# A change to a kernel

A Trainium2 kernel in raw Bass. Each change is traced through the code before it is run; then its result is given, and at the end why.

## The inputs

From the reference program:

~~~python
D_MODEL = 1024
BATCH = 1
SEQ = 512
DEPTH = 2
N_EVEN = (DEPTH + 1) // 2
N_ODD = DEPTH // 2
MLA_HEADS = 8
MLA_Q_RANK = 384
MLA_KV_RANK = 256
MLA_NOPE = 64
MLA_ROPE = 32
MLA_V = 64
MLA_QK = MLA_NOPE + MLA_ROPE
Q_BLOCK = 128
RET_HEADS = 8
RET_DK = 64
RET_DV = 64
RET_CHUNK = 128
RET_DECAY_BASE = 5.0
GLA_HEADS = 4
GLA_DK = 128
GLA_DV = 256
GLA_GATE_RANK = 16
GLA_TAU = 16.0
GLA_CHUNK = 64
D_FF = 2816
CONV_W = 3
ROPE_THETA = 10000.0
EPS = 1e-6
EVEN_SPLIT = (MLA_Q_RANK, MLA_KV_RANK, MLA_ROPE,
              RET_HEADS * RET_DK, RET_HEADS * RET_DK, RET_HEADS * RET_DV, RET_HEADS * RET_DV)
EVEN_IN = MLA_Q_RANK + MLA_KV_RANK + MLA_ROPE + 2 * RET_HEADS * RET_DK + 2 * RET_HEADS * RET_DV
EVEN_OUT = MLA_HEADS * MLA_V + RET_HEADS * RET_DV
ODD_SPLIT = (GLA_HEADS * GLA_DK, GLA_HEADS * GLA_DK, GLA_HEADS * GLA_DV, GLA_HEADS * GLA_DV,
             GLA_GATE_RANK, GLA_GATE_RANK)
ODD_OUT = GLA_HEADS * GLA_DV
D_MIX = D_MODEL
FOX_HEADS = 8
N_GROUPS = 4
def setup_inputs(seed=0):
    out = dict(first_inputs(seed))
    for name, value in second_inputs(seed + 1).items():
        if name != "x":
            out[name + "_2"] = value
    return out
def setup_inputs(seed=0):
    import zlib
    import numpy as np
    out = dict(_drawn_inputs(seed))
    spreads = {}
    factors = {'mla_q_norm': 8.0,
     'mla_kv_norm': 8.0,
     'mla_q_head_norm': 8.0,
     'mla_k_head_norm': 8.0,
     'ret_out_norm': 13.175,
     'gla_b_gate_fwd': 2.996,
     'gla_b_gate_bwd': 3.142,
     'gla_out_norm': 12.255,
     'ffn_conv_b': 2.75,
     's5_a_re_2': 64.0,
     's5_a_im_2': 31.928,
     's5_log_dt_2': 36.304,
     's5_b_re_2': 45.888,
     's5_b_im_2': 49.872,
     's5_c_re_2': 48.296,
     's5_c_im_2': 51.496,
     's5_b_glu_2': 200.0,
     'mlstm_conv_b_2': 48.455,
     'mlstm_i_bias_2': 64.0,
     'moe_b_group_2': 27.109,
     'moe_b_expert_2': 27.149,
     'ffn_norm': 4.205}
    for name, (base, spread) in spreads.items():
        noise = np.random.default_rng([zlib.crc32(name.encode()), seed]).standard_normal(out[name].shape)
        drawn = base * np.exp(spread * noise) if base else spread * noise
        out[name] = jnp.asarray(drawn.astype(out[name].dtype))
    for name, factor in factors.items():
        out[name] = (out[name] * factor).astype(out[name].dtype)
    return out
~~~

## The kernel

This version passes the check below. Parts that the changes do not touch are left out, as marked.

~~~python
from contextlib import ExitStack
import numpy as np
import concourse.bass as bass
from concourse import mybir
ALU = mybir.AluOpType
ACT = mybir.ActivationFunctionType
F32 = mybir.dt.float32
F16 = mybir.dt.float16
U32 = mybir.dt.uint32
I32 = mybir.dt.int32
AX = mybir.AxisListType.X
MUL, ADD, SUB, MAX, MIN = ALU.mult, ALU.add, ALU.subtract, ALU.max, ALU.min
S = 512
D = 1024
KT = 8
FF = 22
# ... lines 17 to 24 left out
ALPHA = 4.0 ** 0.25
# ... lines 26 to 69 left out
    def up(self, *event):
        self.n += 1
        self.at[event] = self.n
        return self.sem, 1
    def dma(self, *event):
        self.n += 16
        self.at[event] = self.n
        return self.sem, 16
    def mark(self, *event):
        self.at[event] = self.n
    def past(self, *event):
        return self.sem, self.at[event]
    def now(self):
        return self.sem, self.n
class Count(Sig):
    def past(self, *event):
        return self.sem, 0
# ... lines 87 to 94 left out
    def wait_ge(self, sem, value):
        if self.seen.get(id(sem), 0) < value:
            self.seen[id(sem)] = value
            self.e.wait_ge(sem, value)
# ... lines 99 to 106 left out
class Kernel:
    def __init__(self, nc, ins, out, ctx):
        self.nc, self.ins, self.out, self.ctx = nc, ins, out, ctx
        self.sems, self.sigs, self.kind = {}, {}, Count
        self.X = self.sb("X", [128, KT, S])
        self.T = self.sb("T", [128, NT, S])
        self.AS = self.sb("AS", [128, 2 * KT, S], F16)
        self.raw = self.sb("raw", [128, 2, SLOT])
        self.WS = self.sb("WS", [128, 2, 2, SLOT], F16)
        self.junk = self.sb("junk", [128, 1024], F16)
        self.cols = self.sb("cols", [128, NCOL])
        self.csts = self.sb("csts", [128, NCST])
# ... lines 119 to 125 stand in the diff
        self.wide8 = self.wide.rearrange("p (t s) -> p t s", t=8)
        self.as_hi = [self.AS[:, i, :] for i in range(KT)]
        self.as_lo = [self.AS[:, KT + i, :] for i in range(KT)]
        self.rows_d = [nc.dram_tensor(f"moe_x{i}", (S, D), F32, kind="Internal").ap() for i in range(2)]
        self.gate_d = nc.dram_tensor("mlstm_gates", (16, S), F32, kind="Internal").ap()
        self.out_d = [nc.dram_tensor(f"moe_y{i}", (16 * 128, D), F32, kind="Internal").ap() for i in range(2)]
    def sb(self, name, shape, dt=F32):
        return self.ctx.enter_context(self.nc.sbuf_tensor(name, shape, dt))
    def s(self, name):
        if name not in self.sigs:
            if name not in self.sems:
                self.sems[name] = self.ctx.enter_context(self.nc.semaphore(name))
            self.sigs[name] = self.kind(self.sems[name])
        return self.sigs[name]
# ... lines 140 to 146 left out
    def col(self, name, i=0, p0=0, p1=128, n=1):
        a = COL[name][0] + i
        return self.cols[p0:p1, a:a + n]
    def cst(self, name, p=128, a=0, n=None):
        c, w = CST[name]
        n = w if n is None else n
        return self.csts[0:p, c + a:c + a + n]
# ... lines 154 to 165 left out
    def weights(self, i):
# ... lines 167 to 205 left out
    e.tensor_scalar(ti, ti, -0.5, 130 + 63.5 + log2n / 2, MUL, ADD).then_inc(*sig.up("half", *event))
# ... lines 207 to 326 left out
def pe_warm(k, e, out, n):
    for _ in range(n):
        e.matmul(out, k.cst("ones"), k.cst("ones"), start=True, stop=True, skip_group_check=True)
# ... lines 330 to 335 left out
    e.activation(out, src, ACT.Ln, scale=1.0 / n, bias=eps).then_inc(*sig.up("ln", *event))
    w.wait_ge(*sig.now())
    e.activation(out, out, ACT.Exp, scale=-0.5).then_inc(*sig.up(*event))
def act_root(e, x, n, eps, sig, *event):
    e.activation(x, x, ACT.Sqrt, scale=1.0 / n, bias=eps).then_inc(*sig.up("root", *event))
# ... lines 341 to 374 left out
    e.tensor_reduce(sm[:, 288:289], sm[:, 256:256 + n], AX, ADD).then_inc(*v.up("sum", tag))
# ... lines 376 to 461 left out
    e.activation(t1, t1, ACT.Exp, scale=-1.0).then_inc(*sig.up("exp", *event))
    w.wait_ge(*sig.now())
    e.activation(t1, t1, ACT.Ln, bias=1.0).then_inc(*sig.up(*event))
# ... lines 465 to 545 left out
def even0_pe(k, e, w):
    m, p, a, v, g = even0_tiles(k), k.s("pe_even0"), k.s("act_even0"), k.s("dve_even0"), k.s("pool_even0")
    PB = k.PB
# ... lines 549 to 642 left out
    def turned(what, j):
# ... lines 644 to 739 left out
def even0_act(k, e, w):
    m, p, a, v, g = even0_tiles(k), k.s("pe_even0"), k.s("act_even0"), k.s("dve_even0"), k.s("pool_even0")
    PB, H = k.PB, k.h
# ... lines 743 to 745 left out
    def normed(i):
        w.wait_ge(*k.s("dve_setup").past("gain"))
        w.wait_ge(*v.past("h", "norm", i))
        e.activation(k.as_hi[i], m.h0[i], ACT.Identity, scale=k.sc[:, 64:65]).then_inc(*a.up("hi", "norm", i))
# ... lines 750 to 786 left out
        e.activation(cos, cos, ACT.Sin, scale=-1.0, bias=k.col("halfpi")).then_inc(*a.up("cos", what))
# ... lines 788 to 845 left out
    def turned(what, j, g):
# ... lines 847 to 854 left out
    def prob(n, u):
# ... lines 856 to 860 left out
        e.activation(m.prob[u][n % 3], PB[MLA_SCORE[n % 2][u]][:, :], ACT.Exp, scale=-1.0, bias=m.low[u][n % 2],
                     accum_out=m.den[u][n % 2]).then_inc(*a.up("prob", n, u))
# ... lines 863 to 929 left out
        e.scalar_tensor_tensor(sin, tmp, -c, sin, MUL, ADD).then_inc(*v.up("rest", what, i))
    w.wait_ge(*v.now())
    e.tensor_scalar(sin, sin, PI_IN, -PI_IN, MIN, MAX).then_inc(*v.up("angle", what))
def even0_dve(k, e, w):
    m, p, a, v, g = even0_tiles(k), k.s("pe_even0"), k.s("act_even0"), k.s("dve_even0"), k.s("pool_even0")
    PB, H = k.PB, k.h
    act = k.normed_parts("even0", 0)
    def normed(i):
        e.scalar_tensor_tensor(m.h0[i], k.x[i], k.col("mix_even", i), m.tmp[2], MUL, MUL).then_inc(*v.up("h", "norm", i))
# ... lines 939 to 995 left out
    for out, name, scale, rest in ((m.qcol, "qhn", -MLA_SCALE, -MLA_SCALE), (m.kcol, "khn", 1.0, 1.0)):
# ... lines 997 to 999 left out
    e.tensor_copy(m.flat, m.ri).then_inc(*v.up("rel", 0))
    w.wait_ge(*v.now())
    e.tensor_scalar(m.flatn, m.flat, -1.0, 0.0, MUL, MAX).then_inc(*v.up("rel", 1))
    e.tensor_scalar(m.flat, m.flat, 0.0, None, MAX).then_inc(*v.up("rel", 2))
# ... lines 1004 to 1032 left out
    def weigh(s, u):
        h, j = 2 * (s // 4) + u, s % 4
        w.wait_ge(*p.past("ret_score", h, j))
        w.wait_ge(*a.past("table", h))
        if s >= 2:
            w.wait_ge(*p.past("ret_value", 2 * ((s - 2) // 4) + u, (s - 2) % 4))
        e.scalar_tensor_tensor(m.st[2 * (s % 2) + u], PB[2 * (s % 2) + u][:, :], 0.125,
                               m.dtab[h % 4][:, 384 - 128 * j:896 - 128 * j], MUL, MUL).then_inc(*v.up("weigh", h, j))
# ... lines 1041 to 1083 left out
        row, r = heads(m.rows[j]), m.kss[:, 8 * j:8 * j + 8].unsqueeze(2)
# ... lines 1085 to 1089 left out
        row, r = heads(m.rows[j]), m.qss[:, 8 * j:8 * j + 8]
# ... lines 1091 to 1107 left out
    def turned(j):
# ... lines 1109 to 1125 left out
        e.tensor_copy(m.probT[1][n % 2], PB[1][:, :]).then_inc(*v.up("turn", n))
# ... lines 1127 to 1174 left out
        stage, before = f"ffn{layer}", ("even0", "odd0")[layer]
        up, down = f"w_up{layer}", f"w_down{layer}"
# ... lines 1177 to 1187 left out
EARLY = 16
# ... lines 1189 to 1195 left out
def s5_pe(k, e, w, t):
# ... lines 1197 to 1209 left out
    if t == S5_KERN:
        w.wait_ge(*v.past("s5_out", 3))
        w.wait_ge(*a.past("s5_turn", 0))
        for c in range(4):
            for z in range(2):
                for q in range(4):
                    st = 32 * (4 * c + q)
                    out = k.PB[4][32 * q:32 * q + 32, 128 * c:128 * c + 128].rearrange("p (j o) -> p j o", j=4)
                    x = e.matmul(out, z5.bb[z][:, st:st + 32], z5.out4[z][:, :, st:st + 32], start=z == 0, stop=z == 1,
                                 skip_group_check=True)
# ... lines 1220 to 1227 left out
        e.activation(z5.cs, z5.cs, ACT.Sin, scale=-1.0, bias=k.col("halfpi")).then_inc(*a.up("s5_cos"))
# ... lines 1229 to 1235 left out
def s5_products(k, e, w, t):
    z5 = s5_at(k)
    a, v, p = k.s("act_ffn1"), k.s("dve_ffn1"), k.s("pe_ffn1")
    def drive(s):
        lr, li = (x.unsqueeze(2).to_broadcast([128, 16, 32]) for x in z5.lam[3 - s])
        d0, d1, b0, b1, spare = (by_pair(x) for x in (*z5.drive, *z5.bb, z5.spare))
# ... lines 1242 to 1254 left out
    def out(j):
        lr, li = (x.unsqueeze(2).to_broadcast([128, 16, 32]) for x in z5.lam[j])
        c0, c1, o0, o1, spare = (by_pair(x) for x in (z5.out[0][0], z5.out[1][0], z5.out[0][j], z5.out[1][j], z5.spare))
# ... lines 1258 to 1268 left out
    if t == S5_B:
        zr, zi = (x.unsqueeze(2).to_broadcast([128, 16, 32]) for x in (z5.zr, z5.zi))
        b0, b1, br, bi, spare = (by_pair(x) for x in (*z5.bb, z5.br, z5.bi, z5.spare))
# ... lines 1272 to 1430 left out
def ffn_act(k, e, w, layer):
# ... lines 1432 to 1451 left out
    for t in range(2 * FF):
# ... lines 1453 to 1457 left out
        if t % 2 == 0:
# ... lines 1459 to 1462 left out
            e.activation(c, k.PB[t % 4][:, :], ACT.Identity, scale=m.tap[(t // 4) % 2][:, 1, i % 2:i % 2 + 1],
                         bias=k.col(f"cb{layer}", i)).then_inc(*a.up("conv", i))
# ... lines 1465 to 1496 left out
def ffn_dve(k, e, w, layer):
# ... lines 1498 to 1506 left out
    def total(g):
        a0, a1 = ((0, EARLY), (EARLY, FF))[g]
# ... lines 1509 to 1511 left out
        e.tensor_reduce(k.small[:, 288:289], k.small[:, 256 + a0:256 + a1], AX, ADD).then_inc(*v.up("sum", "hid", g))
# ... lines 1513 to 1619 left out
    return k.PB[b[0 if q in (1, 2) else 1]][:, 256 * (q // 2):256 * (q // 2) + 256]
# ... lines 1621 to 1641 left out
    PB = k.PB
# ... lines 1643 to 1784 left out
    PB, H = k.PB, k.h
# ... lines 1786 to 1886 left out
    PB, H = k.PB, k.h
# ... lines 1888 to 1957 left out
                    e.tensor_copy(new, ps).then_inc(*v.up("S", h, n, d))
# ... lines 1959 to 1963 left out
                    e.scalar_tensor_tensor(new, old, m.dec[h][d][:, c:c + 1], ps, MUL, ADD).then_inc(*v.up("S", h, n, d))
# ... lines 1965 to 1969 left out
                e.tensor_reduce(k.small[:, 288:289], k.small[:, 256:264], AX, ADD).then_inc(*v.up("sum", "mix"))
# ... lines 1971 to 2028 left out
def pe_layernorm(k, e, w, layer):
# ... lines 2030 to 2039 left out
    for n in range(2):
        for j in range(4):
            x = e.matmul(k.PB[7][32 * j:32 * j + 32, :], m.gwr[:, 4 * n + j, :], k.x[4 * n + j], start=n == 0, stop=n == 1,
                         skip_group_check=True)
# ... lines 2044 to 2055 left out
def pe_moe_row(k, e, w, layer, q, half):
    for i in range(4):
        x = e.transpose(k.PB[q][:, 128 * i:128 * i + 128], k.x[4 * half + i][:, 128 * q:128 * q + 128], k.cst("ident"))
    x.then_inc(*k.s(f"pe_moe{layer}").up("row", q, half))
# ... lines 2060 to 2071 left out
def dve_layernorm(k, e, w, layer):
# ... lines 2073 to 2075 left out
    e.tensor_reduce(m.fold, k.cst("ident").rearrange("p (j e) -> p e j", j=4), AX, ADD).then_inc(*v.up("fold"))
# ... lines 2077 to 2080 left out
    w.wait_ge(*p.past("shift"))
    e.tensor_tensor(m.bias, k.PB[2][:, 0:20], k.col(f"mb{layer}", n=20), ADD).then_inc(*v.up("shift"))
# ... lines 2083 to 2085 left out
def pool_layernorm(k, e, w, layer, *done):
# ... lines 2087 to 2090 left out
    row = 2 * layer
    e.dma_start(k.T[:, 47, 0:160], k.ins[f"w_route{layer}"]).then_inc(*k.s("in_route").dma(layer))
    e.iota(m.slot.bitcast(I32), [[1, S]], base=0, channel_multiplier=0).then_inc(*g.up("slot_int"))
    w.wait_ge(*g.now())
    e.tensor_copy(m.slot, m.slot.bitcast(I32)).then_inc(*g.up("slot"))
# ... lines 2096 to 2101 left out
    e.memset(m.xT[0][0:64, :], 0.0).then_inc(*g.up("zero"))
# ... lines 2103 to 2108 left out
    e.tensor_scalar(m.tok16, m.tok, -2048.0, None, ADD).then_inc(*g.up("tok16"))
    e.tensor_scalar(m.own, m.num, 64.0, -1.0, MUL, ADD).then_inc(*g.up("own"))
    e.dma_start(k.out_d[layer][64 * NU - 64:64 * NU, :], m.xT[0][0:64, :]).then_inc(*k.s("out_zero").dma(layer))
# ... lines 2112 to 2117 stand in the diff
        vv = [k.t(8 + i) for i in range(4)]
        u = [k.t(i) for i in range(16, 20)]
        cum, c, t2, one = (k.t(i, 0, 8) for i in (20, 26, 27, 41))
# ... lines 2121 to 2125 left out
        low, den, inv = ([k.small[:, a + 4 * i:a + 4 * i + 4] for i in range(2)] for a in (224, 248, 312))
# ... lines 2127 to 2130 left out
        sums, totals, tmp = (k.small[:, a:a + 2] for a in (288, 290, 292))
        hi = [k.t(i).bitcast(F16)[:, 0:S] for i in (36, 37, 39)] + k.as_hi[3:]
        lo = [k.t(i).bitcast(F16)[:, S:2 * S] for i in (36, 37, 39)] + k.as_lo[3:]
# ... lines 2134 to 2137 left out
def s5_at(k):
    class At:
        mag, r, kk, cs, sn, f4, mag4 = (k.small[:, 16 * i:16 * i + 16] for i in range(1, 8))
        dt = k.small[:, 224:240]
# ... lines 2142 to 2147 left out
        spare, drive = k.t(0), [k.t(1), k.t(2)]
# ... lines 2149 to 2152 left out
        turn = [(k.t(21), k.t(22)), (k.t(28), k.t(33)), (k.t(12), k.t(13)), (k.t(23), k.t(40))]
# ... lines 2154 to 2198 left out
def even1_pe(k, e, w):
    m, z5 = even1_at(k), s5_at(k)
    p, a, v, g = k.s("pe_even1"), k.s("act_even1"), k.s("dve_even1"), k.s("pool_even1")
    PB = k.PB
# ... lines 2203 to 2272 left out
    def observe(c):
        w.wait_ge(*v.past(*(("y", c - 1) if c else ("s5_x", 1, 3))))
        for j in range(4):
            for q in range(4):
                rows = slice(32 * q, 32 * q + 32)
                o = 128 * c + 32 * j
                e.matmul(PB[7][rows, 128 * j:S], z5.kern[rows, o:o + 32], m.u[c][rows, 0:S - 128 * j], start=j == 0, stop=False,
                         skip_group_check=True)
# ... lines 2281 to 2314 left out
        if bank in FOX_OUT:
            w.wait_ge(*v.past("divide", 6 + FOX_OUT.index(bank)))
        elif bank in FOX_TURN:
# ... lines 2318 to 2338 left out
def even1_act(k, e, w):
    m, z5 = even1_at(k), s5_at(k)
    p, a, v, g = k.s("pe_even1"), k.s("act_even1"), k.s("dve_even1"), k.s("pool_even1")
    PB = k.PB
# ... lines 2343 to 2349 left out
        e.activation(co, co, ACT.Sin, scale=-6.283184, bias=k.col("halfpi")).then_inc(*a.up("cos", q))
        e.activation(si, si, ACT.Sin, scale=6.283184).then_inc(*a.up("sines", q))
# ... lines 2352 to 2395 left out
    def prob(h, i):
# ... lines 2397 to 2402 left out
        e.activation(m.prob[i][:, 0:n], PB[fox_score_bank(h, i)][:, 0:n], ACT.Exp, scale=-1.0,
                     bias=m.low[h % 2][:, i:i + 1], accum_out=m.den[h % 2][:, i:i + 1]).then_inc(*a.up("prob", h, i))
# ... lines 2405 to 2465 left out
def even1_dve(k, e, w):
    m, z5 = even1_at(k), s5_at(k)
    p, a, v, g = k.s("pe_even1"), k.s("act_even1"), k.s("dve_even1"), k.s("pool_even1")
    PB = k.PB
# ... lines 2470 to 2555 left out
        e.tensor_copy(m.probT[i % 2][:, 0:n], PB[FOX_TURN[i % 2]][:, 0:n]).then_inc(*v.up("turn", h, i))
# ... lines 2557 to 2587 left out
    for h in range(8):
# ... lines 2589 to 2608 left out
        if h == 5:
            w.wait_ge(*k.s("act_junk").past("even1", "y", 3))
            e.tensor_reduce(m.sums[:, 0:1], k.small[:, 256:260], AX, ADD).then_inc(*v.up("sum", "y"))
            e.tensor_reduce(m.sums[:, 1:2], k.small[:, 256:264], AX, ADD).then_inc(*v.up("sum", "mix"))
# ... lines 2613 to 2618 left out
def even1_pool(k, e, w):
# ... lines 2620 to 2630 left out
    w.wait_ge(*v.past("sum", "mix"))
    e.partition_all_reduce(m.totals, m.sums, 128, bass.bass_isa.ReduceOp.add).then_inc(*g.up("total", "mix"))
    pool_ahead(k, e, w, "w_out_even_2", range(8))
    pool_layernorm(k, e, w, 0, p.past("back", 3), v.past("lo", "mix", KT - 1))
NE, NU, NB = 16, 32, 16
# ... lines 2636 to 2641 stand in the diff
LAST_OUT = ("w_out_even_2", "w_out_odd_2")
def moe_slots(k, layer):
    i = place(LAST_OUT[layer], 7)[0]
# ... lines 2645 to 2649 left out
def slot(n, u):
    return 2 * (n % 2) + u
def experts(n):
    return (2 * ORDER[n], 2 * ORDER[n] + 1) if ORDER[n] < NE // 2 else None
def sp_moe_up(k, e, w, layer, n, u):
    s, x = slot(n, u), experts(n)[u]
    e.dma_start(moe_slots(k, layer)[0][s], k.ins[f"moe_up{layer}"][128 * x:128 * x + 128, :]).then_inc(
        *k.s(f"in_up{s}").dma(layer, n))
def sp_moe_down(k, e, w, layer, n, u):
    s, x = slot(n, u), experts(n)[u]
# ... lines 2660 to 2673 left out
def moe_at(k, layer):
    class At:
        stage, row = f"moe{layer}", 2 * layer + 1
        gu, dn = moe_slots(k, layer)
        xg = [k.flat(36 + 2 * i, 38 + 2 * i, 1024) for i in range(2)]
        xT = [k.flat(40 + 2 * i, 42 + 2 * i, 1024) for i in range(2)]
        hid, sl, hT = ([k.T[:, t, 256 * i:256 * i + 256] for i in range(2)] for t in (44, 45, 46))
        wr = k.T[:, 47, 0:160].rearrange("p (k e) -> p k e", k=8)
        slot = k.t(48)
        rcol = k.small[:, 156:160]
        ln_rows = [k.X[:, 2 * i:2 * i + 2, :].rearrange("p a b -> p (a b)") for i in range(2)]
        xrow = k.wide.rearrange("p (q d) -> p q d", q=4)
        xflat = k.X[:, :, :].rearrange("p a b -> p (a b)")
        onehot = xflat[:, 0:2048].bitcast(F16).rearrange("p (k s) -> p k s", k=8)
        yst = [k.X[:, 4 + 2 * i:6 + 2 * i, :].rearrange("p a b -> p (a b)") for i in range(2)]
# ... lines 2689 to 2691 left out
        both = k.T[:, 49, 194:258].rearrange("p (q e) -> p q e", q=4)
        more, end, far, one16 = (k.T[:, 49, a:a + 16] for a in (258, 274, 290, 306))
        at, over = (k.T[:, 49, a:a + 64].rearrange("p (q e) -> p q e", q=4) for a in (322, 386))
        pos, rel, w_f = k.T[:, 49, 450:458], k.T[:, 49, 458:466], k.T[:, 49, 466:482]
        fold, gwr = k.T[:, 46, 0:32], k.T[:, 46, 64:320].rearrange("p (k e) -> p k e", k=8)
        bias, parts = k.T[:, 46, 320:340], k.t(44)
        ml, rest, cum64 = (k.T[:, 47, a:a + 64].rearrange("p (q e) -> p q e", q=4) for a in (160, 224, 288))
        before = k.T[:, 46, 384:448].rearrange("p (q e) -> p q e", q=4)
        fresh, cum = k.T[:, 47, 400:416], k.T[:, 47, 416:432]
        own, fresh64 = k.T[:, 47, 432:448], k.T[:, 47, 448:512]
        cmp_ = k.T[:, 45, 0:16 * (NU - NE)].rearrange("p (b e) -> p b e", b=NU - NE)
        lg = k.small[:, 0:80].rearrange("p (a b) -> p a b", a=4)
        top0, group, pen, less = k.small[:, 80:84], *(k.small[:, a:a + 16] for a in (84, 100, 116))
        top1, top2, many, den, w1, w2 = (k.small[:, a:a + 4] for a in (132, 136, 140, 144, 148, 152))
        pos_i, w_i, x_i = (k.small[:, o:o + n].bitcast(U32) for o, n in ((256, 8), (264, NU - NE), (288, NB)))
# ... lines 2707 to 2717 stand in the diff
    m = moe_at(k, layer)
    p, a, v = (k.s(f"{n}_{m.stage}") for n in ("pe", "act", "dve"))
    for q in (0, 2, 1, 3):
        w.wait_ge(*a.past("row", q, 1))
        e.dma_start(k.rows_d[layer][128 * q:128 * q + 128, :], m.xrow[:, q, :]).then_inc(*k.s(f"out_row{q}").dma(layer))
    for n in range(NB):
        if n + 2 < NB and experts(n + 2):
# ... lines 2725 to 2727 left out
        if n == 6:
            w.wait_ge(*p.past("ids", 12))
            for i in range(2):
                e.dma_start(m.ln_rows[i], k.ins["ln_rows"][4 * i + 2 * layer, :].partition_broadcast(128)).then_inc(
                    *k.s(f"in_ln{i}").dma(layer))
        if n > 0:
            sp_moe_out(k, e, w, layer, n - 1)
            if n + 1 < NB and experts(n + 1):
# ... lines 2736 to 2743 stand in the diff
    w.wait_ge(*k.s(f"act_{m.stage}").past("down", b))
    w.wait_ge(*k.s(f"dve_{m.stage}").past("down", b))
    o = 128 * ORDER[b]
    if b == LONE:
        for u in range(2):
            e.dma_start(k.out_d[layer][o:o + 64, 512 * u:512 * u + 512], m.yst[b % 2][64 * u:64 * u + 64, 0:512]).then_inc(
                *k.s(f"out_y{b % 2}").dma(layer, b))
    else:
        e.dma_start(k.out_d[layer][o:o + 128, :], m.yst[b % 2]).then_inc(*k.s(f"out_y{b % 2}").dma(layer, b))
def moe_pe(k, e, w, layer):
    m = moe_at(k, layer)
    p, a, v, g = (k.s(f"{n}_{m.stage}") for n in ("pe", "act", "dve", "pool"))
    PB = k.PB
    def row(q, half):
        if half:
            w.wait_ge(*a.past("row", q, 0))
        pe_moe_row(k, e, w, layer, q, half)
# ... lines 2761 to 2768 left out
    e.matmul(m.upto[:, 16:64], k.cst("ones"), m.before[:, 0:3, :].rearrange("p q e -> p (q e)"), start=False, stop=True,
             skip_group_check=True)
    e.matmul(m.all_, k.cst("ones"), m.before[:, 3, :], start=True, stop=True, skip_group_check=True).then_inc(*p.up("count"))
    row(1, 1)
    row(3, 1)
    def ids(r, b0, b1):
        w.wait_ge(*v.past("match", r, 7, 128 if b1 - b0 == 1 else S))
# ... lines 2776 to 2781 left out
    def turn(b):
        w.wait_ge(*k.s(f"in_x{b % 2}").past(layer, b))
        for half in range(2):
            if b:
                w.wait_ge(*(v if half else a).past("turn", b - 1))
# ... lines 2787 to 2791 left out
            x.then_inc(*p.up("turn", b, half))
# ... lines 2793 to 2810 left out
    def down_lone():
# ... lines 2812 to 2816 left out
        for c in range(2):
            for u in range(2):
                r, n = slice(64 * u, 64 * u + 64), 1024 * c + 512 * u
                x = e.matmul(PB[5][r, :], m.hT[b % 2][:, 64 * c:64 * c + 64], m.dn[s][:, n:n + 512], start=c == 0, stop=c == 1,
                             skip_group_check=True)
# ... lines 2822 to 2824 left out
    def up(b):
        for u in range(2):
            w.wait_ge(*k.s(f"in_up{slot(b, u)}" if experts(b) else f"in_more_up{slot(b, u)}").past(layer, b))
        w.wait_ge(*a.past("turn", b))
        w.wait_ge(*v.past("turn", b))
        if b >= 2:
            w.wait_ge(*v.past("hid", b - 2))
        for c in range(KT):
            for u in range(2):
                r = slice(64 * u, 64 * u + 64)
                x = e.matmul(PB[2 + b % 2][r, :], m.xT[b % 2][:, 128 * c + 64 * u:128 * c + 64 * u + 64],
                             m.gu[slot(b, u)][:, 512 * c:512 * c + 512], start=c == 0, stop=c == KT - 1,
                             skip_group_check=True)
        x.then_inc(*p.up("up", b))
# ... lines 2839 to 2845 left out
    def down(b):
        w.wait_ge(*v.past("hT", b))
        for u in range(2):
            w.wait_ge(*k.s(f"in_down{slot(b, u)}" if experts(b) else f"in_more_down{slot(b, u)}").past(layer, b))
        for half in range(2):
            if b:
                w.wait_ge(*(v if half else a).past("down", b - 1))
# ... lines 2853 to 2860 left out
            x.then_inc(*p.up("down", b, half))
# ... lines 2862 to 2864 left out
    pe_warm(k, e, PB[0][:, 0:128], 8)
    ids(0, 1, 4)
    pe_warm(k, e, PB[0][:, 0:128], 18)
    turn(0)
    for b in range(NB):
# ... lines 2870 to 2876 left out
        if b + 1 < NB:
# ... lines 2878 to 2880 left out
        elif b > 0:
            down(b - 1)
        if b == LONE:
# ... lines 2884 to 2899 stand in the diff
    PB = k.PB
    w.wait_ge(*k.s(f"pe_{MIXER[layer]}").past("rstd"))
    e.activation(m.rcol, PB[6][:, :].rearrange("p (q c) -> p q c", q=4)[:, :, 0], ACT.Copy).then_inc(*a.up("rcol"))
    w.wait_ge(*a.now())
    for half in range(2):
        for q in (0, 2, 1, 3):
            w.wait_ge(*p.past("row", q, half))
            e.activation(m.xrow[:, q, 512 * half:512 * half + 512], PB[q][:, :], ACT.Identity, scale=m.rcol[:, q:q + 1]).then_inc(
                *a.up("row", q, half))
# ... lines 2909 to 2913 left out
    def turn(b):
# ... lines 2915 to 2917 left out
        else:
            w.wait_ge(*k.s("out_zero").past(layer))
        for i in range(4):
            c = 8 * (m.row - 1) + i
            e.activation(m.xT[b % 2][:, 128 * i:128 * i + 128], PB[0][:, 128 * i:128 * i + 128], ACT.Identity,
                         scale=k.col("lng", c), bias=k.col("lnb", c)).then_inc(*a.up("turn", b))
    def down(b):
        w.wait_ge(*p.past("down", b, 0))
        if b >= 2:
            w.wait_ge(*k.s(f"out_y{b % 2}").past(layer, b - 2))
        e.activation(m.yst[b % 2][:, 0:512], PB[5][:, :], ACT.Copy).then_inc(*a.up("down", b))
# ... lines 2929 to 2933 left out
    def down_lone():
        w.wait_ge(*p.past("down", LONE))
        w.wait_ge(*k.s(f"out_y{LONE % 2}").past(layer, LONE - 2))
        e.activation(m.yst[LONE % 2][0:64, 0:512], PB[5][0:64, :], ACT.Copy).then_inc(*a.up("down", LONE))
    turn(0)
    for b in range(NB):
        silu(b, 128 if b == LONE else 256)
        if b + 1 < NB:
            turn(b + 1)
        if b == LONE + 1:
            down_lone()
        elif b > 0:
# ... lines 2946 to 2959 stand in the diff
        e.activation(m.junk, m.z[q], ACT.Square, bias=m.neg[:, q:q + 1], accum_out=m.var[:, q:q + 1]).then_inc(
# ... lines 2961 to 2975 stand in the diff
            e.activation(k.as_hi[i], k.x[i], ACT.Identity, scale=s).then_inc(*a.up("hi", "x", i))
def moe_dve(k, e, w, layer):
    m = moe_at(k, layer)
    p, a, v, g = (k.s(f"{n}_{m.stage}") for n in ("pe", "act", "dve", "pool"))
    PB = k.PB
    def wide(a, n=4):
        return a.unsqueeze(2).to_broadcast([128, 4, n])
    def first(n, src, mx, eq, cum, fresh):
# ... lines 2984 to 2986 left out
        e.tensor_tensor(eq, src, wide(mx, src.shape[2]), ALU.is_equal).then_inc(*v.up("equal", n))
# ... lines 2988 to 2991 left out
        e.scalar_tensor_tensor(flat, cum, 1.0, flat, ALU.is_equal, MUL).then_inc(*v.up("first", n))
# ... lines 2993 to 2995 left out
    w.wait_ge(*k.s(f"dve_{MIXER[layer]}").past("shift"))
    e.tensor_tensor(m.lg, by4(PB[5][:, 0:80]), m.bias.unsqueeze(1).to_broadcast([128, 4, 20]), ADD).then_inc(*v.up("lg"))
# ... lines 2998 to 3005 left out
    e.scalar_tensor_tensor(m.rest, pairs[0], -FAR, m.ml, MUL, ADD).then_inc(*v.up("rest"))
    first(2, m.rest, m.top2, pairs[1], cum64, m.fresh64)
    w.wait_ge(*v.now())
    e.tensor_tensor(m.both, pairs[0], pairs[1], ADD).then_inc(*v.up("both"))
    w.wait_ge(*v.now())
    e.tensor_tensor(m.before[:, 1, :], m.both[:, 0, :], m.both[:, 1, :], ADD).then_inc(*v.up("before", 1))
    e.tensor_copy(m.before[:, 0, :], m.both[:, 0, :]).then_inc(*v.up("before", 0))
    w.wait_ge(*v.now())
    e.tensor_tensor(m.before[:, 2, :], m.before[:, 1, :], m.both[:, 2, :], ADD).then_inc(*v.up("before", 2))
    w.wait_ge(*v.now())
    e.tensor_tensor(m.before[:, 3, :], m.before[:, 2, :], m.both[:, 3, :], ADD).then_inc(*v.up("before", 3))
# ... lines 3017 to 3049 left out
    def match(r, k0, k1, c0=0, c1=S):
# ... lines 3051 to 3054 left out
        for i in range(k0, k1):
            if i == 0 and r > 0:
                e.tensor_scalar(m.rel, m.pos, float(512 * r), None, SUB).then_inc(*v.up("rel", r))
                w.wait_ge(*v.now())
            e.tensor_scalar(m.onehot[:, i, c0:c1], m.slot[:, c0:c1], (m.rel if r else m.pos)[:, i:i + 1], None,
                            ALU.is_equal).then_inc(*v.up("match", r, i, c1))
# ... lines 3061 to 3065 left out
    def turn(b):
# ... lines 3067 to 3069 left out
        else:
            w.wait_ge(*k.s("out_zero").past(layer))
        for i in range(4):
            c = 8 * (m.row - 1) + 4 + i
            e.tensor_scalar(m.xT[b % 2][:, 512 + 128 * i:640 + 128 * i], PB[1][:, 128 * i:128 * i + 128], k.col("lng", c),
                            k.col("lnb", c), MUL, ADD).then_inc(*v.up("turn", b))
    def down(b):
        w.wait_ge(*p.past("down", b, 1))
        if b >= 2:
            w.wait_ge(*k.s(f"out_y{b % 2}").past(layer, b - 2))
        e.tensor_copy(m.yst[b % 2][:, 512:1024], PB[6][:, :]).then_inc(*v.up("down", b))
# ... lines 3081 to 3096 left out
    e.scalar_tensor_tensor(m.w1, m.den, 1.0, m.many, ADD, MUL).then_inc(*v.up("weight", 0))
    w.wait_ge(*v.now())
    e.reciprocal(m.w1, m.w1).then_inc(*v.up("weight", 1))
    w.wait_ge(*v.now())
    e.tensor_tensor(m.w2, m.w1, m.den, MUL).then_inc(*v.up("weights"))
# ... lines 3102 to 3107 left out
    def turned(b, n):
        w.wait_ge(*p.past("turn_hid", b))
        if b >= 2:
            w.wait_ge(*p.past("down", b - 2))
        e.tensor_copy(m.hT[b % 2][:, 0:n], PB[4][:, 0:n]).then_inc(*v.up("hT", b))
    def down_lone():
# ... lines 3114 to 3119 stand in the diff
            ids(4 * IDS_AFTER[b], 4 * IDS_AFTER[b] + 4)
        if b + 1 < NB:
            turn(b + 1)
# ... lines 3123 to 3126 left out
        turned(b, 128 if b == LONE else 256)
        if b >= 8:
            q, n = (b - 8) // 2, b % 2
            w.wait_ge(*k.s(f"in_ln{n}").past(layer))
            if n:
# ... lines 3132 to 3138 stand in the diff
            match((b + 1) // 2, 4 * ((b + 1) % 2), 4 * ((b + 1) % 2) + 4)
    down(NB - 1)
    def normed(q):
# ... lines 3142 to 3165 stand in the diff
    for i in range(KT):
        if i in (2, 4):
            x_odd(i + 3)
# ... lines 3169 to 3173 left out
def moe_pool(k, e, w, layer):
    m = moe_at(k, layer)
    p, a, v, g = (k.s(f"{n}_{m.stage}") for n in ("pe", "act", "dve", "pool"))
    def load_x(b):
        if b < NB:
            w.wait_ge(*v.past("ids", ORDER[b]))
# ... lines 3180 to 3183 left out
            at = bass.IndirectOffsetOnAxis(m.x_i[:, ORDER[b]:ORDER[b] + 1], 0)
            e.indirect_dma_start(m.xg[b % 2], None, k.rows_d[layer], at, bounds_check=S - 1, oob_is_err=False).then_inc(
# ... lines 3186 to 3188 left out
    def more(n, u):
        return bass.IndirectOffsetOnAxis(m.w_i[:, 2 * ORDER[n] - NE + u:2 * ORDER[n] - NE + u + 1], 0)
    for b in range(NB):
        load_x(b + 2)
        if b + 2 < NB and not experts(b + 2):
            w.wait_ge(*v.past("w_i"))
            w.wait_ge(*p.past("up", b))
            for u in range(1 if b + 2 == LONE else 2):
                s = slot(b + 2, u)
                e.indirect_dma_start(m.gu[s], None, k.ins[f"moe_up{layer}"], more(b + 2, u), bounds_check=128 * NE - 1,
                                     oob_is_err=False).then_inc(*k.s(f"in_more_up{s}").dma(layer, b + 2))
        if b and b + 1 < NB and not experts(b + 1):
            w.wait_ge(*p.past("down", b - 1))
            for u in range(1 if b + 1 == LONE else 2):
                s = slot(b + 1, u)
# ... lines 3204 to 3212 stand in the diff
            e.indirect_dma_start(m.y[2 * q + i], None, k.out_d[layer], at).then_inc(*k.s(f"in_y{2 * q + i}").dma(layer))
def odd1_at(k):
    class At:
        qk = [k.t(i) for i in range(16)]
# ... lines 3217 to 3219 left out
        tap = [k.small[:, 32 + 16 * i:48 + 16 * i].rearrange("p (j t) -> p j t", j=4) for i in range(2)]
# ... lines 3221 to 3224 left out
        ac = k.small[:, 0:32].rearrange("p (j h) -> p j h", j=4)
        dd = [k.wide8[:, i, :] for i in range(3)]
        sel = k.wide[0:20, 3 * S:8 * S]
# ... lines 3228 to 3230 left out
        den = [k.T[0:r, 40, 128 * i:128 * i + 128] for i, r in enumerate(rows)]
        floor = [k.T[0:r, 40, 256 + 128 * i:384 + 128 * i] for i, r in enumerate(rows)]
# ... lines 3233 to 3243 left out
def odd1_pe(k, e, w):
    m, p, a, v, g = odd1_at(k), k.s("pe_odd1"), k.s("act_odd1"), k.s("dve_odd1"), k.s("pool_odd1")
    PB = k.PB
# ... lines 3247 to 3281 left out
    def value(n):
# ... lines 3283 to 3290 left out
        e.matmul(b[:, lo:S], m.vv[:, j, 128 * h:128 * h + 128], st[:, lo:S], start=j == 0, stop=j == 3,
                 skip_group_check=True).then_inc(*p.up("value", n))
# ... lines 3293 to 3331 left out
def odd1_act(k, e, w):
    m, p, a, v, g = odd1_at(k), k.s("pe_odd1"), k.s("act_odd1"), k.s("dve_odd1"), k.s("pool_odd1")
    PB, name = k.PB, "w_in_odd_2"
# ... lines 3335 to 3337 left out
    for t in range(16):
# ... lines 3339 to 3341 left out
        e.activation(m.qk[t], PB[t % 4][:, :], ACT.Identity, scale=m.tap[(t // 4) % 2][:, 3, t % 4:t % 4 + 1],
                     bias=k.col("mcb", t)).then_inc(*a.up("conv", t))
# ... lines 3344 to 3357 left out
    e.activation(m.en, m.t1, ACT.Exp, scale=-1.0).then_inc(*a.up("en"))
# ... lines 3359 to 3399 left out
    PB, name = k.PB, "w_in_odd_2"
# ... lines 3401 to 3739 left out
        up = a["ffn_w_up"][l]
# ... lines 3741 to 3744 left out
        up = np.concatenate([a["moe_w_gate_2"][l], a["moe_w_up_2"][l]], 2).reshape(16, 8, 128, 512)
        out[f"moe_up{l}"] = np.ascontiguousarray(up.transpose(0, 2, 1, 3)).reshape(16 * 128, 4096)
        down = a["moe_w_down_2"][l].reshape(16, 2, 128, 1024)
# ... lines 3748 to 3782 left out
~~~

## The check

Each version is built for the chip and then run in the instruction-level simulator with its race detector on. The run must end, and the outputs must be finite and agree with the reference within bounds. A version can fail by a data race, a semaphore race, a deadlock, NaN or inf, wrong values, a read of memory that it has not written, or a refusal by the build. The simulator fills memory that was never written with NaN and refuses most reads of bytes that still belong to an earlier tile.

## Change 1, to the kernel above

~~~diff
--- before.py
+++ after.py
@@ -119,7 +119,8 @@
         self.small = self.sb("small", [128, 320])
         self.sc = self.sb("sc", [128, 96])
         self.wf = self.sb("wf", [128, 64])
-        self.PB = [ctx.enter_context(nc.psum_tensor(f"PB{i}", [128, S], F32)) for i in range(8)]
+        self.PS = ctx.enter_context(nc.psum_tensor("PB", [128, 8 * S], F32))
+        self.PB = [self.PS[:, S * i:S * i + S] for i in range(8)]
         self.x = [self.X[:, i, :] for i in range(KT)]
         self.h = [self.T[:, 42 + i, :] for i in range(KT)]
         self.wide = self.AS[:, :, :].rearrange("p a b -> p (a b)").bitcast(F32)
@@ -2112,6 +2113,9 @@
     w.wait_ge(*k.s("in_route").past(layer))
     e.tensor_tensor(m.gwr[:, :, 0:20], m.wr, k.col("lng", 8 * row, n=8).unsqueeze(2).to_broadcast([128, 8, 20]), MUL).then_inc(
         *g.up("gain_route"))
+    for u in range(2):
+        o = 128 * ORDER[NB - 1] + 64 * u
+        e.dma_start(k.out_d[layer][o:o + 64, :], m.xT[0][0:64, :]).then_inc(*k.s("out_zero").dma(layer))
 def even1_at(k):
     class At:
         fq, fk = [k.t(i) for i in range(4)], [k.t(4 + i) for i in range(4)]
@@ -2636,6 +2640,7 @@
 ORDER = (0, 1, 2, 15, 3, 4, 14, 5, 6, 13, 7, 8, 12, 9, 11, 10)
 LONE = 3
 IDS_AFTER = {1: 3, 3: 1, 5: 2}
+MINE = 6
 MIXER = ("even1", "odd1")
 FAR = 1e30
 NEVER = 1e4
@@ -2707,11 +2712,17 @@
         upto, all_ = k.PB[6][:, 0:64], k.PB[6][:, 64:80]
         y = [k.flat(2 * i, 2 * i + 2, 1024) for i in range(8)]
         z = [k.flat(16 + 2 * q, 18 + 2 * q, 1024) for q in range(4)]
+        mine = [k.T[:, 47, 128 * i:128 * i + 128] for i in range(2)]
+        mineT, spare = slot, k.T[:, 47, 256:384]
+        blocks = [k.PS[:, 1024 * q:1024 * q + 1024] for q in range(4)]
+        turned = [k.PS[:, :].rearrange("p (q c) -> p q c", q=4)[:, :, 128 * i:128 * i + 128] for i in range(8)]
         junk = k.flat(24, 26, 1024)
-        mu, var, neg = (k.small[:, o:o + 4] for o in (80, 84, 92))
+        mu, var, neg, shift = (k.small[:, o:o + 4] for o in (80, 84, 92, 96))
     return At
 def by4(a):
     return a.rearrange("p (a b) -> p a b", a=4)
+def by_block(a):
+    return a.rearrange("p (q c) -> p q c", q=4)
 def by_group(a):
     return a.rearrange("p q (g e) -> p q g e", g=4)
 def moe_sp(k, e, w, layer):
@@ -2736,8 +2747,8 @@
                 w.wait_ge(*p.past("down", n - 1))
                 for u in range(2):
                     sp_moe_down(k, e, w, layer, n + 1, u)
-    sp_moe_out(k, e, w, layer, NB - 1)
     w.wait_ge(*p.past("down", NB - 1))
+    w.wait_ge(*k.s("in_y7").past(layer))
     sp_load(k, e, w, place(LAST_OUT[layer], 7)[0] + 3)
 def sp_moe_out(k, e, w, layer, b):
     m = moe_at(k, layer)
@@ -2884,16 +2895,45 @@
             turn_hid_lone()
         else:
             turn_hid(b)
+        if 0 <= b - MINE < 4:
+            w.wait_ge(*v.past("mine", b - MINE))
+            c = 128 * (b - MINE)
+            e.transpose(PB[7][:, c:c + 128], m.mine[b % 2], k.cst("ident")).then_inc(*p.up("mine", b - MINE))
     down(NB - 1)
-    w.wait_ge(*v.past("sum", 0))
-    pe_warm(k, e, PB[0][:, 384:512], 16)
+    def rest(q):
+        w.wait_ge(*v.past("rest", q, 1))
+        if q == 0:
+            w.wait_ge(*a.past("turn", NB - 1))
+            w.wait_ge(*v.past("turn", NB - 1))
+        if q == 2:
+            w.wait_ge(*a.past("down", NB - 1))
+        if q == 3:
+            w.wait_ge(*v.past("mineT"))
+        for half in range(2):
+            e.matmul(PB[2 * q + half], k.cst("ident"), m.xrow[:, q, 512 * half:512 * half + 512], start=True, stop=False,
+                     skip_group_check=True)
+    def own(q):
+        w.wait_ge(*a.past("down", NB - 1))
+        w.wait_ge(*v.past("down", NB - 1))
+        w.wait_ge(*v.past("mineT"))
+        for half in range(2):
+            x = e.matmul(PB[2 * q + half], m.mineT[:, 128 * q:128 * q + 128],
+                         m.yst[(NB - 1) % 2][:, 512 * half:512 * half + 512], start=False, stop=True, skip_group_check=True)
+        x.then_inc(*p.up("rest", q))
+    rest(0)
+    rest(1)
+    own(0)
+    own(1)
+    for q in (2, 3):
+        rest(q)
+        own(q)
     for q in range(4):
-        if q:
-            pe_warm(k, e, PB[0][:, 384:512], 5)
-        w.wait_ge(*v.past("z", q))
+        w.wait_ge(*v.past("sum", q))
+        pe_warm(k, e, PB[2 * q][:, 0:128], 6)
+        w.wait_ge(*(v if q == 3 else a).past("z", q))
         for i in range(KT):
-            e.transpose(PB[i][:, 128 * q:128 * q + 128], m.z[q][:, 128 * i:128 * i + 128], k.cst("ident")).then_inc(
-                *p.up("out", q, i))
+            e.transpose(PB[2 * q + i // 4][:, 128 * (i % 4):128 * (i % 4) + 128], m.z[q][:, 128 * i:128 * i + 128],
+                        k.cst("ident")).then_inc(*p.up("out", q, i))
 def moe_act(k, e, w, layer):
     m = moe_at(k, layer)
     p, a, v, g = (k.s(f"{n}_{m.stage}") for n in ("pe", "act", "dve", "pool"))
@@ -2946,14 +2986,10 @@
             down(b - 1)
     e.preload_act_table_set(ROOT)
     down(NB - 1)
-    def weigh(q):
-        w.wait_ge(*k.s(f"in_y{2 * q}").past(layer))
-        w.wait_ge(*v.past("weights"))
-        e.activation(m.y[2 * q], m.y[2 * q], ACT.Identity, scale=m.w1[:, q:q + 1]).then_inc(*a.up("weigh", q))
-    weigh(0)
+    def normed(q):
+        w.wait_ge(*v.past("shift", q))
+        e.activation(m.z[q], m.z[q], ACT.Identity, scale=m.var[:, q:q + 1], bias=m.shift[:, q:q + 1]).then_inc(*a.up("z", q))
     for q in range(4):
-        if q < 3:
-            weigh(q + 1)
         w.wait_ge(*v.past("sum", q))
         e.activation(m.neg[:, q:q + 1], m.mu[:, q:q + 1], ACT.Copy, scale=-1.0 / D).then_inc(*a.up("mean", q))
         w.wait_ge(*a.now())
@@ -2961,15 +2997,17 @@
             *a.up("square", q))
         w.wait_ge(*a.now())
         act_root(e, m.var[:, q:q + 1], D, k.col("eps5"), a, q)
+        if q:
+            normed(q - 1)
     if m.row < 3:
         s = k.sc[:, 68 + m.row:69 + m.row]
     w.wait_ge(*k.s("dve_setup").past("gain"))
     for j in range(2):
-        w.wait_ge(*k.s(f"out_y{j}").past(layer, NB - 1 - (NB - 1 - j) % 2))
+        w.wait_ge(*k.s(f"out_y{j}").past(layer, NB - 2 - (NB - 2 - j) % 2))
     for i in range(KT):
         if i % 2 == 0:
             w.wait_ge(*p.past("out", 3, i))
-            e.activation(k.x[i], PB[i][:, :], ACT.Identity, scale=k.col("lng", 8 * m.row + i),
+            e.activation(by_block(k.x[i]), m.turned[i], ACT.Identity, scale=k.col("lng", 8 * m.row + i),
                          bias=k.col("lnb", 8 * m.row + i)).then_inc(*a.up("x", i))
         if m.row < 3:
             w.wait_ge(*(v if i % 2 else a).past("x", i))
@@ -3114,6 +3152,15 @@
         w.wait_ge(*p.past("down", LONE))
         w.wait_ge(*k.s(f"out_y{LONE % 2}").past(layer, LONE - 2))
         e.tensor_copy(m.yst[LONE % 2][64:128, 0:512], PB[5][64:128, :]).then_inc(*v.up("down", LONE))
+    def mine(q):
+        c = 128 * (ORDER[NB - 1] % 4)
+        if q >= 2:
+            w.wait_ge(*p.past("mine", q - 2))
+        for j, weight in enumerate((m.w1, m.w2)):
+            e.tensor_scalar(m.spare if j else m.mine[q % 2], m.slot[:, c:c + 128], m.rel[:, 4 * j + q:4 * j + q + 1],
+                            weight[:, q:q + 1], ALU.is_equal, MUL).then_inc(*v.up("mine_part", q, j))
+        w.wait_ge(*v.now())
+        e.tensor_tensor(m.mine[q % 2], m.mine[q % 2], m.spare, ADD).then_inc(*v.up("mine", q))
     for b in range(NB):
         hid(b, 128 if b == LONE else 256)
         if b in IDS_AFTER:
@@ -3132,7 +3179,13 @@
                 w.wait_ge(*v.past("rest", q, 0))
             else:
                 w.wait_ge(*k.s(f"out_row{q}").past(layer))
-            e.tensor_tensor(m.xrow[:, q, :], m.xrow[:, q, :], m.ln_rows[n], ADD if n else MUL).then_inc(*v.up("rest", q, n))
+            a0, a1 = (m.ln_rows[1], m.xrow[:, q, :]) if n else (m.xrow[:, q, :], m.ln_rows[0])
+            e.scalar_tensor_tensor(m.xrow[:, q, :], a0, ALPHA, a1, MUL, ADD if n else MUL).then_inc(*v.up("rest", q, n))
+        if 0 <= b - MINE < 4:
+            mine(b - MINE)
+        if b == MINE + 4:
+            w.wait_ge(*p.past("mine", 3))
+            e.tensor_copy(m.mineT, PB[7][:, :]).then_inc(*v.up("mineT"))
         if b == 0:
             match(3, 0, 8)
         elif b < 5:
@@ -3142,24 +3195,26 @@
         w.wait_ge(*a.past("root", q))
         e.reciprocal(m.var[:, q:q + 1], m.var[:, q:q + 1]).then_inc(*v.up("rstd", q))
         w.wait_ge(*v.now())
-        e.tensor_scalar(m.z[q], m.z[q], m.neg[:, q:q + 1], m.var[:, q:q + 1], ADD, MUL).then_inc(*v.up("z", q))
+        if q < 3:
+            e.tensor_tensor(m.shift[:, q:q + 1], m.neg[:, q:q + 1], m.var[:, q:q + 1], MUL).then_inc(*v.up("shift", q))
+        else:
+            e.tensor_scalar(m.z[q], m.z[q], m.neg[:, q:q + 1], m.var[:, q:q + 1], ADD, MUL).then_inc(*v.up("z", q))
     for q in range(4):
-        a0, a1 = m.y[2 * q], m.y[2 * q + 1]
+        w.wait_ge(*k.s(f"in_y{2 * q}").past(layer))
+        w.wait_ge(*p.past("rest", q))
+        e.scalar_tensor_tensor(m.z[q], m.y[2 * q], m.w1[:, q:q + 1], m.blocks[q], MUL, ADD).then_inc(*v.up("weigh", q))
         w.wait_ge(*k.s(f"in_y{2 * q + 1}").past(layer))
-        w.wait_ge(*a.past("weigh", q))
-        e.scalar_tensor_tensor(a0, a1, m.w2[:, q:q + 1], a0, MUL, ADD).then_inc(*v.up("weigh", q))
-        w.wait_ge(*v.now())
-        w.wait_ge(*v.past("rest", q, 1))
-        e.scalar_tensor_tensor(m.z[q], m.xrow[:, q, :], ALPHA, a0, MUL, ADD, accum_out=m.mu[:, q:q + 1]).then_inc(
+        w.wait_ge(*v.now())
+        e.scalar_tensor_tensor(m.z[q], m.y[2 * q + 1], m.w2[:, q:q + 1], m.z[q], MUL, ADD, accum_out=m.mu[:, q:q + 1]).then_inc(
             *v.up("sum", q))
         if q:
             normed(q - 1)
     normed(3)
     for j in range(2):
-        w.wait_ge(*k.s(f"out_y{j}").past(layer, NB - 1 - (NB - 1 - j) % 2))
+        w.wait_ge(*k.s(f"out_y{j}").past(layer, NB - 2 - (NB - 2 - j) % 2))
     def x_odd(i):
         w.wait_ge(*p.past("out", 3, i))
-        e.tensor_scalar(k.x[i], PB[i][:, :], k.col("lng", 8 * m.row + i), k.col("lnb", 8 * m.row + i), MUL, ADD).then_inc(
+        e.tensor_scalar(by_block(k.x[i]), m.turned[i], k.col("lng", 8 * m.row + i), k.col("lnb", 8 * m.row + i), MUL, ADD).then_inc(
             *v.up("x", i))
     x_odd(1)
     x_odd(3)
@@ -3204,9 +3259,9 @@
                 e.indirect_dma_start(m.dn[s], None, k.ins[f"moe_down{layer}"], more(b + 1, u), bounds_check=128 * NE - 1,
                                      oob_is_err=False).then_inc(*k.s(f"in_more_down{s}").dma(layer, b + 1))
     w.wait_ge(*v.past("pos_i"))
-    w.wait_ge(*p.past("down", NB - 1))
+    w.wait_ge(*p.past("down", NB - 2))
     for j in range(2):
-        w.wait_ge(*k.s(f"out_y{j}").past(layer, NB - 1 - (NB - 1 - j) % 2))
+        w.wait_ge(*k.s(f"out_y{j}").past(layer, NB - 2 - (NB - 2 - j) % 2))
     for q in range(4):
         for i in range(2):
             at = bass.IndirectOffsetOnAxis(m.pos_i[:, 4 * i + q:4 * i + q + 1], 0)
~~~

### Trace

1. Inventory, in diff order.
- `PS` replaces eight PSUM tensors; `PB[i]` are slices of it.
- `pool_layernorm`: two more zero DMAs on `out_zero`, rows 1280 to 1407.
- `MINE = 6`.
- `moe_at`: `mine`, `spare` in T tile 47; `mineT` on `slot` (tile 48); `blocks`, `turned` views; `shift` at small 96:100.
- `moe_sp`: the last `sp_moe_out` goes, a wait on `in_y7` comes.
- `moe_pe`: transposes of `mine` into PB[7], then `rest`/`own` matmuls, new output layout.
- `moe_act`: `weigh` goes, `normed(q - 1)` comes, `out_y` indices change, reads go through `m.turned[i]`.
- `moe_dve`: `mine`, `mineT`, ALPHA folded into `rest`, new sums, `x_odd` through `m.turned`.
- `moe_pool`: waits for `down` 14 instead of 15.

2. Space and shape. Eight banks of 2 KiB make 16 KiB, the same PSUM. `blocks[q]` covers banks 2q and 2q+1. The Trainium skill says one instruction may read several PSUM banks. `scalar_tensor_tensor` has one PSUM input there, which is legal.

3. Are the zero rows right? ORDER[15] = 10, so o = 1280 and 1344. Each writes 64 rows from the zeroed `xT[0]`. Three DMAs add 48 to `out_zero`; `past(layer)` is the last recorded value, and both `turn(0)` calls wait for it before writing `xT[0]`. No partial count is used. Block 15 of the loop is no longer stored, so gathers aimed there fetch zeros, and no row is added twice.

4. Does `rel` hold the right offset? The last matches are b=3 and b=4, r=2, so rel = pos - 1024. `mine` takes slot columns 128*(10%4) = 256 to 383. Equality means pos 1280 to 1407, which is block 10. Column `4*j+q` agrees with `pos_i[:, 4*i+q]`. The weights are written before the loop, and the `v.now()` wait after `rel` at b=3 covers them.

5. Lifetimes of `mine`. Columns 0:384 of tile 47 held `wr`, `ml`, `rest` and `cum64`, routing data of before the loop. `own` begins at 432 and is not touched. At q=2 (b=8) DVE waits for `mine` 0 on PE; q=3 waits for 1. `mineT` overwrites `slot` at b=10, after the last read at b=9 on the same queue, with `p.past("mine", 3)` waited. PB[7] has columns 0, 128, 256, 384 filled at b=6 to 9. Other users of PB[7] in the stage are in left-out lines; the last `ids` work printed on DVE is b=5, ahead of `mine(0)`.

6. Can PE and DVE block each other? At b=6 PE issues `turn_hid(6)`, then waits for `mine` 0. DVE needs `turn_hid` 6 for `turned(6)`, then issues `mine(0)`. At b=9 the same. At b=10 DVE needs `mine` 3, issued at the end of PE's b=9. No cycle.

7. The accumulation. `rest(0)` opens PB[0] and PB[1] after both `turn` 15 events. `rest(1)` opens PB[2], PB[3]; `down(15)` waited for `hT` 15, which follows the readers of those banks and of PB[4]. PB[5] has `a.past("down", 15)`, PB[6] has `v.past("down", 15)` from earlier `own`, PB[7] has `mineT`. Each bank gets start=True over all 512 columns, then `own` with start=False, so written bits are set. Values: b=8 gives x*ALPHA*g, b=9 adds ALPHA*beta. `own` multiplies [slot, token] by [slot, d], the right orientation. Unused slots multiply by zero; their `yst` rows were stored whole before, and nothing printed makes them non-finite.

8. Early gathers. With `down` 14 done, PE has passed `up(15)`. `y` occupies T tiles 0 to 15. Whether `dn` of slots 2 and 3 lies there is decided in lines 2645 to 2649, left out. Semaphores: out_y0 at b=14, out_y1 at b=13, matching `NB - 2 - (NB - 2 - j) % 2`. The rows stored are all landed.

9. Normalisation. `shift` = neg*var after `v.now()`, then ACT computes z*rstd + shift, equal to the old form. `normed(2)` on ACT comes in trip q=3; DVE issues `shift` 2 after `sum` 3 and needs `root` 2, issued earlier. No cycle. q=3 goes through `tensor_scalar` on DVE. `shift` at 96:100 lies in the dead `group`.

10. The final transposes. Chunk i of block q goes to bank 2q + i//4, columns 128*(i%4). `turned[i]` takes offset 1024q + 128i, the same place, and the output view is 4 by 128. Values agree. `pe_warm` on PB[2q] follows `sum` q, after DVE's read of the block.

11. Are the banks kept apart in that tail? For q=3, i=0 PE writes PB[6][:, 0:128] and increments `out, 3, 0`. ACT waits only for that and reads `turned[0]`, banks 0, 2, 4 and 6. PE goes straight on with i=1 into PB[6][:, 128:256], with no wait between. So ACT reads bank 6 while PE may write it, on all four quadrants.
Likewise DVE `x_odd(1)` waits for `out, 3, 1` and reads banks 0, 2, 4, 6 columns 128:256, while ACT is reading the same banks for `turned[0]`; neither engine waits for the other. For i=4 and up the same happens with banks 1, 3, 5, 7. Before the change chunk i had bank i to itself, so ACT on even and DVE on odd chunks never met PE or each other.

12. Does disjointness of columns rescue it? The Trainium skill's PSUM page says any two engines on one bank and quadrant at once raise `PSUM_COLLISION`, disjoint columns and read against read included. Semaphores must guard the bank, and here they guard the 128-column chunk only. By contrast `down_lone` splits PB[5] at partition 64, different quadrants.

13. Weighing. Routing, offsets, accumulation, counts and lifetimes hold in the printed lines. The fault found is the shared-bank access in the last loop, ordered by bytes but not by bank; all the waits involved let it happen on the ordinary schedule. The overlap of `y` with `dn` stays unseen and ranks below it. If the detector judged PSUM by bytes alone, the shared-bank access in the last loop would pass. The forecast is a PSUM bank conflict between PE's q=3 transposes and the ACT/DVE reads of `m.turned`.

Verdict before the run: it fails with a data race (chance of passing: 44 in 100).

### Result

The version failed with a data race.

~~~text
PsumBankConflict: PSUM bank conflict (core 0): Activation READ(PB) and the earlier PE WRITE(PB) both use PSUM bank 6, partitions 0-31, and nothing orders them: the earlier instruction is PE instruction #7578 and engine Activation is only synchronized with PE instructions through #7575.
Prior Instruction I-9051 :  PE Matmult out=[dt.float32@PB_set+3456:[[4096, 128], [1, 128]]] in=[dt.float32@csts_set:[[1447, 128], [1, 128]], dt.float32@T_set+11648:[[25600, 128], [1, 128]]] start_tensor_calc=True stop_tensor_calc=True is_transpose=True tile_size=(128, 128) tile_position=(0, 0)  update:S[pe_moe0]++1
Current Instruction I-13998 : ACT Activation wait:S[pe_moe0]>=142 out=[dt.float32@X_set:[[4096, 128], [1, 512]]] in=[dt.float32@PB_set:[[4096, 128], [1024, 4], [1, 128]], dt.float32@cols_set+291:[[579, 128], [1, 1]], dt.float32@cols_set+259:[[579, 128], [1, 1]], 0] func=ActivationFunctionType.Identity  update:S[act_moe0]++1
~~~

## Trying a fix

Step 11 found it: PE #7578, at PB+3456, is q=3, i=3 in bank 6; `pe_moe0`>=142 covers #7575, i=0. Even chunks need ACT-only banks, odd chunks DVE-only ones, each awaiting its last transpose; PE must hold later stages until all eight reads finish.

~~~diff
--- before.py
+++ after.py
@@ -2716,5 +2716,6 @@
         mineT, spare = slot, k.T[:, 47, 256:384]
         blocks = [k.PS[:, 1024 * q:1024 * q + 1024] for q in range(4)]
-        turned = [k.PS[:, :].rearrange("p (q c) -> p q c", q=4)[:, :, 128 * i:128 * i + 128] for i in range(8)]
+        turned = [k.PS[:, :].rearrange("p (q c) -> p q c", q=4)[:, :, o:o + 128]
+                  for o in (0, 512, 128, 640, 256, 768, 384, 896)]
         junk = k.flat(24, 26, 1024)
         mu, var, neg, shift = (k.small[:, o:o + 4] for o in (80, 84, 92, 96))
@@ -2933,6 +2934,8 @@
         w.wait_ge(*(v if q == 3 else a).past("z", q))
         for i in range(KT):
-            e.transpose(PB[2 * q + i // 4][:, 128 * (i % 4):128 * (i % 4) + 128], m.z[q][:, 128 * i:128 * i + 128],
+            e.transpose(PB[2 * q + i % 2][:, 128 * (i // 2):128 * (i // 2) + 128], m.z[q][:, 128 * i:128 * i + 128],
                         k.cst("ident")).then_inc(*p.up("out", q, i))
+    w.wait_ge(*a.past("x", KT - 2))
+    w.wait_ge(*v.past("x", KT - 1))
 def moe_act(k, e, w, layer):
     m = moe_at(k, layer)
@@ -3007,5 +3010,5 @@
     for i in range(KT):
         if i % 2 == 0:
-            w.wait_ge(*p.past("out", 3, i))
+            w.wait_ge(*p.past("out", 3, KT - 2))
             e.activation(by_block(k.x[i]), m.turned[i], ACT.Identity, scale=k.col("lng", 8 * m.row + i),
                          bias=k.col("lnb", 8 * m.row + i)).then_inc(*a.up("x", i))
@@ -3214,5 +3217,5 @@
         w.wait_ge(*k.s(f"out_y{j}").past(layer, NB - 2 - (NB - 2 - j) % 2))
     def x_odd(i):
-        w.wait_ge(*p.past("out", 3, i))
+        w.wait_ge(*p.past("out", 3, KT - 1))
         e.tensor_scalar(by_block(k.x[i]), m.turned[i], k.col("lng", 8 * m.row + i), k.col("lnb", 8 * m.row + i), MUL, ADD).then_inc(
             *v.up("x", i))
~~~

ACT waits for the last even transpose and reads banks 0, 2, 4, 6; DVE waits for the last odd one and reads 1, 3, 5, 7. The writer and both view offsets agree. The closing PE waits hold the next stage off and need no later PE work, so no cycle is visible. Remaining risks are a detector that widens strided views to the banks between, and a fault hidden after this point. Chance of passing: 80 in 100.

The patched version passed the check.

The run confirms that the printed stages pass with the shared banks ordered; it was not run on a chip. The patch cures the fault, keeps `blocks` and `m.turned`, and gives up the overlap of ACT's first reads with the q=3 transposes up to i=6, and of DVE's with those up to i=7; ACT may still read the even banks while i=7 is written into bank 7. The first try's "PE must hold later stages" rests on left-out lines of the next stage: the two closing PE waits guard against an early write there, may be more order than needed, and no run tested them alone.

## Why change 1 failed

The rule is in the Trainium skill's PSUM page and in the message: two engines need an order per bank and quadrant, even at disjoint columns. Before the change chunk i had `PB[i]` to itself, so after `out, 3, i` PE wrote only higher banks, and ACT and DVE read different ones.

A chip is exposed too: by the skill page such an overlap raises `PSUM_COLLISION` and the reader mostly gets wrong data. Not run on a chip.

The trace in hindsight. The forecast was right, and by the real cause. Step 11 decided it: after `out, 3, 0` "PE goes straight on with i=1 into PB[6][:, 128:256]". The message names a later chunk of the same run of transposes instead. Step 12 supplied the bank rule.

The result settles step 13's doubt about a detector that "judged PSUM by bytes alone": it judges by bank. The ACT against DVE overlap, also in step 11, is real by the code but not named by the message; the patched version lacks it, because even chunks lie in banks 0, 2, 4 and 6 and odd chunks in banks 1, 3, 5 and 7.

Step 8 rested on left-out lines for `y` against `dn`, and step 5 for other users of PB[7]. The patched version keeps both and passes the simulator, which says nothing of a chip.

To carry over. When a change moves PSUM outputs so that pieces with separate semaphore events share a bank, check each reader against every write and read by another engine in that bank and quadrant that may run at the same time, not only against its own columns.
